# A change to a kernel

A Trainium2 kernel in Tile. Each change is traced through the code before it is run; then its result is given, and at the end why.

## The inputs

From the reference program:

~~~python
D_MODEL = 1024
BATCH = 1
SEQ = 1024
DEPTH = 1
RET_HEADS = 4
RET_QK_DIM = 128
RET_V_DIM = 256
RET_CHUNK = 128
RET_QK_W = RET_HEADS * RET_QK_DIM
RET_V_W = RET_HEADS * RET_V_DIM
NA_HEADS = 8
NA_HEAD_DIM = 64
NA_W = NA_HEADS * NA_HEAD_DIM
GRID_W = 64
NA_WIN_ROWS = 8
NA_WIN_COLS = 16
NA_Q_BLOCK_COLS = 16
NA_K_BLOCK_COLS = 32
NA_REL_ROWS = 2 * NA_WIN_ROWS - 1
NA_REL_COLS = 2 * NA_WIN_COLS - 1
D_FF = 2816
RMS_EPS = 1e-6
ROPE_BASE = 10000.0
NEG_INF = -1e30
MIX_SPLITS = (RET_QK_W, RET_QK_W, RET_V_W, RET_V_W, NA_W, NA_W, NA_W, D_MODEL, D_MODEL)
MIX_IN_W = sum(MIX_SPLITS)
kernel_name = "hybrid_retention_natten_macaron_block"
_drawn_inputs = setup_inputs
def setup_inputs(seed: int = 0) -> dict:
    key = jax.random.key(seed)
    ks = jax.random.split(key, 20)
    f32 = jnp.float32
    def w(k, shape, fan_in):
        return jax.random.normal(k, (DEPTH,) + shape, f32) * (fan_in ** -0.5)
    def gain(k):
        return 1.0 + 0.05 * jax.random.normal(k, (DEPTH, D_MODEL), f32)
    gamma0 = 1.0 - 2.0 ** (-5.0 - np.arange(RET_HEADS, dtype=np.float32))
    logit0 = jnp.asarray(np.log(gamma0 / (1.0 - gamma0)), f32)
    return {
        "x": jax.random.normal(ks[0], (BATCH, SEQ, D_MODEL), f32),
        "ffn1_pre_norm": gain(ks[1]),
        "ffn1_w_in": w(ks[2], (D_MODEL, 2 * D_FF), D_MODEL),
        "ffn1_w_out": w(ks[3], (D_FF, D_MODEL), D_FF),
        "ffn1_post_norm": gain(ks[4]),
        "mix_pre_norm": gain(ks[5]),
        "w_mix_in": w(ks[6], (D_MODEL, MIX_IN_W), D_MODEL),
        "ret_decay_fwd": logit0[None] + 0.1 * jax.random.normal(ks[7], (DEPTH, RET_HEADS), f32),
        "ret_decay_bwd": logit0[None] + 0.1 * jax.random.normal(ks[8], (DEPTH, RET_HEADS), f32),
        "na_rel_bias": 0.02 * jax.random.normal(ks[9], (DEPTH, NA_HEADS, NA_REL_ROWS, NA_REL_COLS), f32),
        "w_ret_out": w(ks[10], (RET_V_W, D_MODEL), RET_V_W),
        "w_na_out": w(ks[11], (NA_W, D_MODEL), NA_W),
        "w_mix_out": w(ks[12], (D_MODEL, D_MODEL), D_MODEL),
        "mix_post_norm": gain(ks[13]),
        "ffn2_pre_norm": gain(ks[14]),
        "ffn2_w_in": w(ks[15], (D_MODEL, 2 * D_FF), D_MODEL),
        "ffn2_w_out": w(ks[16], (D_FF, D_MODEL), D_FF),
        "ffn2_post_norm": gain(ks[17]),
    }
def setup_inputs(seed=0):
    import zlib
    import numpy as np
    out = dict(_drawn_inputs(seed))
    spreads = {}
    factors = {'na_rel_bias': 8.0, 'ffn2_post_norm': 3.635}
    for name, (base, spread) in spreads.items():
        noise = np.random.default_rng([zlib.crc32(name.encode()), seed]).standard_normal(out[name].shape)
        drawn = base * np.exp(spread * noise) if base else spread * noise
        out[name] = __import__('jax').numpy.asarray(drawn.astype(out[name].dtype))
    for name, factor in factors.items():
        out[name] = (out[name] * factor).astype(out[name].dtype)
    return out
~~~

## The kernel

This version passes the check below.

~~~python
from contextlib import ExitStack
import numpy as np
import concourse.bass as bass
import concourse.tile as tile
from concourse import mybir
from concourse.masks import make_identity
from concourse._compat import with_exitstack
F32 = mybir.dt.float32
F32R = mybir.dt.float32r
AF = mybir.ActivationFunctionType
ALU = mybir.AluOpType
AX = mybir.AxisListType
PSUM = bass.MemoryType.PSUM
DRAM = bass.MemoryType.DRAM
P = 128
D = 1024
S = 1024
KT = D // P
TT = S // P
DFF = 2816
FT = DFF // P
EPS = 1e-6
RH = 4
NHP = 4
KEY_OFF = (0, 8, 24, 32)
RET_SCALE = 128 ** -0.5
class Core:
    def __init__(self, tc, const, wpool, psum, dram):
        self.tc, self.nc = tc, tc.nc
        self.const, self.wpool, self.psum, self.dram = const, wpool, psum, dram
        nc = self.nc
        self.ident = const.tile([P, P], F32, name="ident")
        make_identity(nc, self.ident)
        self.mhalf = const.tile([P, 8], F32, name="mhalf")
        nc.gpsimd.memset(self.mhalf, -0.5)
        self.small = None
    def split(self, h, l, src, scale=None):
        nc = self.nc
        hf = h.bitcast(F32)
        if scale is None:
            nc.scalar.copy(h, src)
            nc.vector.tensor_tensor(l, src, hf, ALU.subtract)
        else:
            nc.scalar.activation(h, src, AF.Copy, scale=scale)
            nc.vector.scalar_tensor_tensor(l, src, scale, hf, op0=ALU.mult, op1=ALU.subtract)
    def store(self, dst, src):
        self.nc.gpsimd.dma_start(dst, src)
    def raw(self, src, n=D):
        raw = self.wpool.tile([P, D], F32, tag="wraw", name="wraw", bufs=3)
        self.nc.sync.dma_start(raw[:, :n], src)
        return raw
    def piece(self, src):
        h = self.wpool.tile([P, 512], F32R, tag="wh", name="wh", bufs=8)
        l = self.wpool.tile([P, 512], F32R, tag="wl", name="wl", bufs=8)
        self.split(h, l, src)
        return h, l
    def load_w(self, src):
        raw = self.raw(src)
        return [self.piece(raw[:, b * 512:(b + 1) * 512]) for b in range(2)]
    def mm3(self, ps, a, b, start, stop):
        mm = self.nc.tensor.matmul
        mm(ps, a[0], b[0], start=start, stop=False)
        mm(ps, a[0], b[1], start=False, stop=False)
        mm(ps, a[1], b[0], start=False, stop=stop)
    def bank(self, tag="ps", bufs=6):
        return self.psum.tile([P, 512], F32, tag=tag, name=tag, bufs=bufs)
    def rstd(self, ms, n):
        r = self.small.tile([P, 8], F32, tag="rstd", name="rstd", bufs=4)
        self.nc.gpsimd.tensor_tensor(r[:, :n], ms, self.mhalf[:, :n], ALU.pow)
        return r
    def norm_T(self, x, gain, t, pool, put):
        nc = self.nc
        xn = pool.tile([P, D], F32, tag="tmp", name="tmp", bufs=3)
        ss = self.small.tile([P, 2], F32, tag="ss", name="ss", bufs=4)
        nc.scalar.activation(xn, x, AF.Square, scale=1.0 / 32.0, accum_out=ss[:, 0:1])
        nc.vector.tensor_scalar(ss[:, 1:2], ss[:, 0:1], EPS, None, ALU.add)
        r = self.rstd(ss[:, 1:2], 1)
        nc.vector.scalar_tensor_tensor(xn, x, r[:, 0:1], gain, op0=ALU.mult, op1=ALU.mult)
        for g in range(2):
            pt = self.bank("pt", 2)
            for j in range(4):
                k = 4 * g + j
                nc.tensor.transpose(pt[:, j * P:(j + 1) * P], xn[:, k * P:(k + 1) * P], self.ident)
            put(t, g, pt.rearrange("p (k t) -> p k t", k=4))
    def proj_T(self, w, xop, nk, bank, h):
        for k in range(nk):
            ks = slice((k % 4) * P, (k % 4 + 1) * P)
            self.mm3(bank, [p[:, ks] for p in w[k // 4]], xop(k, h), k == 0, k == nk - 1)
    def out_proj(self, nk, lhs, wload, done, tail=2):
        for toks in ((0, 1, 2), (3, 4, 5), (6, 7)):
            banks = {t: [self.bank() for _ in range(2)] for t in toks}
            def one(t, k, a, w):
                for b in range(2):
                    self.mm3(banks[t][b], a[t], w[b], k == 0, k == nk - 1)
            for k in range(nk - tail):
                w, a = wload(k), lhs(k, toks)
                for t in toks:
                    one(t, k, a, w)
            last = [(k, lhs(k, toks), wload(k)) for k in range(nk - tail, nk)]
            for t in toks:
                for k, a, w in last:
                    one(t, k, a, w)
                done(t, banks[t])
class Filler:
    def __init__(self, gen):
        self.gen, self.marks = gen, set()
    def step(self):
        m = next(self.gen, "end")
        if m == "end":
            return False
        if m is not None:
            self.marks.add(m)
        return True
    def __call__(self, n):
        for _ in range(n):
            if not self.step():
                return
    def until(self, mark):
        while mark not in self.marks:
            assert self.step()
    def drain(self):
        while self.step():
            pass
class Ep:
    def __init__(self, c, pool, post, pre, half, resid, dst, put):
        self.c, self.pool, self.half, self.resid, self.dst, self.put = c, pool, half, resid, dst, put
        nc = c.nc
        self.post = pool.tile([P, D], F32, tag="gpost", name="gpost", bufs=1)
        nc.sync.dma_start(self.post, post)
        self.pre = None
        if pre is not None:
            self.pre = pool.tile([P, D], F32, tag="gpre", name="gpre", bufs=1)
            nc.sync.dma_start(self.pre, pre)
    def __call__(self, t, banks):
        c, nc = self.c, self.c.nc
        y = self.pool.tile([P, D], F32, tag="tmp", name="tmp", bufs=3)
        x = self.pool.tile([P, D], F32, tag="epx", name="epx", bufs=2)
        nc.sync.dma_start(x, self.resid(t))
        ss = c.small.tile([P, 3], F32, tag="ss3", name="ss3", bufs=4)
        f = 4.0 if self.half else 1.0
        for b in range(2):
            nc.scalar.activation(y[:, b * 512:(b + 1) * 512], banks[b], AF.Square,
                                 scale=(1.0 / 16.0 if self.half else 1.0 / 32.0), accum_out=ss[:, b:b + 1])
        nc.vector.tensor_scalar(ss[:, 2:3], ss[:, 0:1], ss[:, 1:2], f * EPS, ALU.add, ALU.add)
        r = c.rstd(ss[:, 2:3], 1)
        for b in range(2):
            bs = slice(b * 512, (b + 1) * 512)
            nc.vector.scalar_tensor_tensor(y[:, bs], banks[b], r[:, 0:1], self.post[:, bs],
                                           op0=ALU.mult, op1=ALU.mult)
        (nc.gpsimd if t < 6 else nc.vector).tensor_tensor(x, y, x, ALU.add)
        c.store(self.dst(t), x)
        if self.pre is not None:
            c.norm_T(x, self.pre, t, self.pool, self.put)
def plain_put(c, xop):
    def put(t, g, pt):
        ts = slice(t * P, (t + 1) * P)
        c.split(xop[0][g][:, :, ts], xop[1][g][:, :, ts], pt)
    return put
class Winograd:
    NAMES = ("a11", "a12", "a22", "s1", "s2", "s3", "s4")
    def __init__(self, c, pool, tmp):
        self.c, self.tmp = c, tmp
        self.op = {n: [pool.tile([P, 4, 512], F32R, name=f"{n}{q}") for q in "hl"] for n in self.NAMES}
    def part(self, n, ts):
        return [q[:, :, ts] for q in self.op[n]]
    def put(self, t, g, pt):
        c, nc = self.c, self.c.nc
        ts = slice((t % 4) * P, (t % 4 + 1) * P)
        if t < 4:
            c.split(*self.part(("a11", "a12")[g], ts), pt)
            return
        def tmp():
            return self.tmp.tile([P, 4, P], F32, tag="cmb", name="cmb", bufs=4)
        h1, l1 = [q.bitcast(F32) for q in self.part("a11", ts)]
        h2, l2 = [q.bitcast(F32) for q in self.part("a12", ts)]
        if g == 0:
            self.a21, self.s3 = tmp(), tmp()
            nc.scalar.copy(self.a21, pt)
            eng = nc.gpsimd if t < 6 else nc.vector
            eng.tensor_tensor(self.s3, h1, self.a21, ALU.subtract)
            eng.tensor_tensor(self.s3, self.s3, l1, ALU.add)
            return
        a21, s3 = self.a21, self.s3
        c.split(*self.part("a22", ts), pt)
        nc.vector.tensor_tensor(a21, pt, a21, ALU.add)
        c.split(*self.part("s3", ts), s3)
        nc.vector.tensor_tensor(s3, pt, s3, ALU.subtract)
        c.split(*self.part("s1", ts), a21)
        c.split(*self.part("s2", ts), s3)
        eng = nc.gpsimd if t < 7 else nc.vector
        eng.tensor_tensor(s3, h2, s3, ALU.subtract)
        eng.tensor_tensor(s3, s3, l2, ALU.add)
        c.split(*self.part("s4", ts), s3)
def xslice(xop):
    def f(k, h):
        s = slice(h * 512, (h + 1) * 512)
        return xop[0][k // 4][:, k % 4, s], xop[1][k // 4][:, k % 4, s]
    return f
class FfnIn:
    LEAD = 3
    def __init__(self, c, w_in, x, gd):
        self.c, self.w_in, self.x, self.gd = c, w_in, x, gd
        self.begun = []
    def product(self, a, b):
        bank = self.c.bank()
        ah, al = self.x.op[a]
        b = self.c.piece(b)
        for k in range(4):
            self.c.mm3(bank, [p[:, k * P:(k + 1) * P] for p in b], (ah[:, k], al[:, k]), k == 0, k == 3)
        return bank
    def lead(self):
        gs = [self.c.raw(self.w_in[i]) for i in range(self.LEAD)]
        self.begun = [(self.product("a11", g[:, :512]), self.product("a12", g[:, 512:])) for g in gs]
    def run(self, pool):
        c, nc = self.c, self.c.nc
        tt = nc.vector.tensor_tensor
        def tmp(tag, bufs):
            return pool.tile([P, 512], F32, tag=tag, name=tag, bufs=bufs)
        for i in range(FT):
            g, u = c.raw(self.w_in[i]), c.raw(self.w_in[FT + i])
            b11, b21, b12, b22 = g[:, :512], g[:, 512:], u[:, :512], u[:, 512:]
            t1, t2, t3, t4 = (tmp(f"t{n}", 1) for n in range(1, 5))
            c1, u2, u3 = tmp("c1", 2), tmp("u2", 2), tmp("u3", 2)
            gt = pool.tile([P, S], F32, tag="gt", name="gt", bufs=2)
            g0, g1 = gt[:, :512], gt[:, 512:]
            p1 = self.begun[i][0] if i < self.LEAD else self.product("a11", b11)
            nc.scalar.copy(c1, p1)
            tt(t1, b12, b11, ALU.subtract)
            tt(t2, b22, t1, ALU.subtract)
            p6 = self.product("s2", t2)
            tt(u2, p6, c1, ALU.add)
            p2 = self.begun[i][1] if i < self.LEAD else self.product("a12", b21)
            tt(c1, p2, c1, ALU.add)
            nc.scalar.activation(c1, c1, AF.Silu)
            tt(t3, b22, b12, ALU.subtract)
            p7 = self.product("s3", t3)
            tt(u3, p7, u2, ALU.add)
            p5 = self.product("s1", t1)
            tt(g1, p5, u3, ALU.add)
            tt(u2, p5, u2, ALU.add)
            tt(t4, b21, t2, ALU.subtract)
            p4 = self.product("a22", t4)
            tt(u3, p4, u3, ALU.add)
            nc.scalar.activation(u3, u3, AF.Silu)
            p3 = self.product("s4", b22)
            tt(g0, p3, u2, ALU.add)
            tt(g0, c1, g0, ALU.mult)
            tt(g1, u3, g1, ALU.mult)
            c.store(self.gd[i], gt)
def stream(c, pool, src):
    def lhs(k, toks):
        n = len(toks) * P
        raw = pool.tile([P, 384], F32, tag="graw", name="graw", bufs=2)
        h = pool.tile([P, 384], F32R, tag="gh", name="gh", bufs=3)
        l = pool.tile([P, 384], F32R, tag="gl", name="gl", bufs=3)
        c.nc.sync.dma_start(raw[:, :n], src(k)[:, toks[0] * P:toks[0] * P + n])
        c.split(h[:, :n], l[:, :n], raw[:, :n])
        return {t: (h[:, j * P:(j + 1) * P], l[:, j * P:(j + 1) * P]) for j, t in enumerate(toks)}
    return lhs
def na_core(c, pool, hp, d, bias, fill):
    nc = c.nc
    raw = [pool.tile([P, S], F32, tag=f"{n}raw", name=f"{n}raw", bufs=1) for n in "qk"]
    op = []
    for j, n in enumerate("qk"):
        nc.sync.dma_start(raw[j], d[f"n{n}"][hp])
        h = pool.tile([P, S], F32R, tag=f"{n}h", name=f"{n}h", bufs=1)
        l = pool.tile([P, S], F32R, tag=f"{n}l", name=f"{n}l", bufs=1)
        c.split(h, l, raw[j])
        op.append((h, l))
    (qh, ql), (kh, kl) = op
    ot = pool.tile([P, 16, 64], F32, tag="ot", name="ot", bufs=1)
    vop = {}
    def vload(cb):
        vr = pool.tile([P, 4, P], F32, tag="vraw", name="vraw", bufs=2)
        vh = pool.tile([P, 4, P], F32R, tag="vh", name="vh", bufs=2)
        vl = pool.tile([P, 4, P], F32R, tag="vl", name="vl", bufs=2)
        nc.sync.dma_start(vr, d["nvg"][cb][:, :, hp * P:(hp + 1) * P].rearrange("t p d -> p t d"))
        c.split(vh, vl, vr)
        vop[cb] = vh, vl
    def scores(rg, cb, bt):
        s = pool.tile([P, 2, 384], F32, tag="s", name="s", bufs=2)
        p = pool.tile([P, 2, 384], F32, tag="p", name="p", bufs=2)
        st = c.small.tile([P, 6], F32, tag="nast", name="nast", bufs=4)
        r0, off = 4 * rg, KEY_OFF[cb]
        qs = slice((rg * 4 + cb) * P, (rg * 4 + cb + 1) * P)
        for e in range(2):
            es = slice(64 * e, 64 * e + 64)
            bk = c.bank()[:, :384]
            bv = bk.rearrange("p (r c) -> p r c", c=32)
            def kv(t):
                return t[es].rearrange("p (r c) -> p r c", c=64)[:, r0:r0 + 12, off:off + 32]
            c.mm3(bv, (qh[es, qs], ql[es, qs]), (kv(kh), kv(kl)), True, True)
            nc.vector.tensor_tensor_reduce(s[:, e], bk, bt[:, e], scale=1.0, scalar=-3.0e38,
                                           op0=ALU.add, op1=ALU.max, accum_out=st[:, e:e + 1])
        nc.vector.tensor_scalar(st[:, 2:4], st[:, 0:2], -1.0, None, ALU.mult)
        for e in range(2):
            nc.scalar.activation(p[:, e], s[:, e], AF.Exp, bias=st[:, 2 + e:3 + e], accum_out=st[:, 4 + e:5 + e])
        rc = c.small.tile([P, 2], F32, tag="narc", name="narc", bufs=4)
        nc.vector.reciprocal(rc, st[:, 4:6])
        for e in range(2):
            nc.vector.tensor_scalar(p[:, e], p[:, e], rc[:, e:e + 1], None, ALU.mult)
        return p
    def flip(p):
        pth = pool.tile([P, 6, P], F32R, tag="pth", name="pth", bufs=2)
        ptl = pool.tile([P, 6, P], F32R, tag="ptl", name="ptl", bufs=2)
        for g in range(2):
            pt = c.bank("pt", 2)
            for j in range(3):
                i = 3 * g + j
                nc.tensor.transpose(pt[:, j * P:(j + 1) * P], p[:, i % 2, (i // 2) * P:(i // 2 + 1) * P], c.ident)
            c.split(pth[:, 3 * g:3 * g + 3], ptl[:, 3 * g:3 * g + 3],
                    pt[:, :384].rearrange("p (k t) -> p k t", k=3))
        return pth, ptl
    def values(rg, cb, pt):
        pth, ptl = pt
        po = c.bank()
        vh, vl = vop[cb]
        for k in range(3):
            c.mm3(po[:, :256].rearrange("p (e t) -> p e t", e=2), (vh[:, rg + k], vl[:, rg + k]),
                  (pth[:, 2 * k:2 * k + 2], ptl[:, 2 * k:2 * k + 2]), k == 0, k == 2)
        for e in range(2):
            es = slice(64 * e, 64 * e + 64)
            nc.scalar.copy(ot[es, 8 * rg:8 * rg + 8, 16 * cb:16 * cb + 16],
                           po[es, e * P:(e + 1) * P].rearrange("p (r c) -> p r c", c=16))
    fill(14)
    prev = None
    for var, units in ((0, ((0, 0),)), (3, ((1, 0),)), (1, ((0, 1), (0, 2))), (4, ((1, 1), (1, 2))),
                       (2, ((0, 3),)), (5, ((1, 3),))):
        bt = pool.tile([P, 2, 384], F32, tag="bt", name="bt", bufs=2)
        nc.sync.dma_start(bt, bias[hp, var])
        for rg, cb in units:
            if cb not in vop:
                vload(cb)
            p = scores(rg, cb, bt)
            fill(3)
            if prev:
                pt = flip(prev[2])
                fill(3)
                values(prev[0], prev[1], pt)
                fill(2)
            prev = rg, cb, p
    fill(4)
    pt = flip(prev[2])
    fill(3)
    values(prev[0], prev[1], pt)
    c.store(d["no"][hp], ot.rearrange("p r c -> p (r c)"))
class Decays:
    def __init__(self, c, pool, logits, tabs):
        nc = c.nc
        t = pool.tile([P, 8, 6], F32, name="dect")
        x = pool.tile([P, 8], F32, name="decx")
        nc.sync.dma_start(x, logits)
        a, e, z, w, s, lg = (t[:, :, i] for i in range(6))
        nc.vector.tensor_scalar(a, x, -1.0, None, ALU.mult)
        nc.vector.tensor_tensor(a, a, x, ALU.min)
        nc.scalar.activation(e, a, AF.Exp)
        nc.vector.tensor_scalar(w, e, 2.0, None, ALU.add)
        nc.vector.reciprocal(w, w)
        nc.vector.tensor_tensor(z, e, w, ALU.mult)
        nc.vector.tensor_tensor(w, z, z, ALU.mult)
        nc.vector.memset(s, 1.0 / 17.0)
        for n in (15, 13, 11, 9, 7, 5, 3, 1):
            nc.vector.tensor_tensor(s, s, w, ALU.mult)
            nc.vector.tensor_scalar(s, s, 1.0 / n, None, ALU.add)
        nc.vector.tensor_tensor(s, s, z, ALU.mult)
        nc.vector.tensor_scalar(lg, x, 0.0, None, ALU.min)
        nc.vector.scalar_tensor_tensor(lg, s, -2.0, lg, op0=ALU.mult, op1=ALU.add)
        self.lg = lg
        tb = pool.tile([P, 4], F32, name="dectb")
        nc.sync.dma_start(tb, tabs[:, 256:260])
        df = pool.tile([P, 2, P], F32, name="decd")
        nc.sync.dma_start(df.rearrange("p a b -> p (a b)"), tabs[:, :256])
        self.qd = pool.tile([P, 2, RH], F32, name="decq")
        self.kd = pool.tile([P, 2, RH], F32, name="deck")
        self.gc = pool.tile([P, 2, RH], F32, name="decg")
        self.dm = pool.tile([P, RH, P], F32, name="decm")
        for b in range(2):
            ls = lg[:, 4 * b:4 * b + 4]
            nc.vector.tensor_scalar(self.qd[:, b], ls, tb[:, b:b + 1], None, ALU.mult)
            nc.vector.tensor_scalar(self.kd[:, b], ls, tb[:, 2 + b:3 + b], None, ALU.mult)
            nc.vector.tensor_scalar(self.gc[:, b], ls, 128.0, None, ALU.mult)
        for h in range(RH):
            nc.vector.tensor_scalar(self.dm[:, h], df[:, 0], lg[:, h:h + 1], None, ALU.mult)
            nc.vector.scalar_tensor_tensor(self.dm[:, h], df[:, 1], lg[:, 4 + h:5 + h], self.dm[:, h],
                                           op0=ALU.mult, op1=ALU.add)
        for q in (self.qd, self.kd, self.gc, self.dm):
            nc.scalar.activation(q, q, AF.Exp)
        for q in (self.kd, self.dm):
            nc.vector.tensor_scalar(q, q, RET_SCALE, None, ALU.mult)
def ret_core(c, pool, h, d, dec, fill):
    nc = c.nc
    NC = TT
    ops = {}
    raw = {}
    for n in "qk":
        raw[n] = pool.tile([P, S], F32, tag=f"{n}raw", name=f"{n}raw", bufs=1)
        nc.sync.dma_start(raw[n], d[f"r{n}"][h])
        hh = pool.tile([P, S], F32R, tag=f"{n}h", name=f"{n}h", bufs=1)
        ll = pool.tile([P, S], F32R, tag=f"{n}l", name=f"{n}l", bufs=1)
        c.split(hh, ll, raw[n])
        ops[n] = hh, ll
    def vchunk(cc):
        vr = pool.tile([P, 256], F32, tag="vraw", name="vraw", bufs=2)
        vh = pool.tile([P, 256], F32R, tag="vh", name="vh", bufs=2)
        vl = pool.tile([P, 256], F32R, tag="vl", name="vl", bufs=2)
        nc.sync.dma_start(vr, d["rv"][cc][:, h * 256:(h + 1) * 256])
        c.split(vh, vl, vr)
        return vh, vl
    def kdec(b):
        kh = pool.tile([P, NC, P], F32R, tag="kdh", name="kdh", bufs=1)
        kl = pool.tile([P, NC, P], F32R, tag="kdl", name="kdl", bufs=1)
        for g in range(2):
            pt = c.bank("pt", 2)
            for j in range(4):
                nc.tensor.transpose(pt[:, j * P:(j + 1) * P], raw["k"][:, (4 * g + j) * P:(4 * g + j + 1) * P], c.ident)
            c.split(kh[:, 4 * g:4 * g + 4], kl[:, 4 * g:4 * g + 4],
                    pt.rearrange("p (k t) -> p k t", k=4), scale=dec.kd[:, b, h:h + 1])
        return kh, kl
    def update(b, kd, cc, v, old):
        up = c.bank()[:, :256]
        c.mm3(up, (kd[0][:, cc], kd[1][:, cc]), v, True, True)
        new = pool.tile([P, 256], F32, tag=f"st{b}", name=f"st{b}", bufs=2)
        if old is None:
            nc.scalar.copy(new, up)
        else:
            nc.vector.scalar_tensor_tensor(new, old, dec.gc[:, b, h:h + 1], up, op0=ALU.mult, op1=ALU.add)
        return new
    sbh = pool.tile([P, NC - 1, 256], F32R, tag="sbh", name="sbh", bufs=1)
    sbl = pool.tile([P, NC - 1, 256], F32R, tag="sbl", name="sbl", bufs=1)
    fill(8)
    kb = kdec(1)
    fill(4)
    st = None
    for cc in range(NC - 1, 0, -1):
        st = update(1, kb, cc, vchunk(cc), st)
        c.split(sbh[:, cc - 1], sbl[:, cc - 1], st)
        fill(2)
    kf = kdec(0)
    fill(4)
    def scores(cc):
        cs = slice(cc * P, (cc + 1) * P)
        sc = c.bank()[:, :P]
        c.mm3(sc, (ops["k"][0][:, cs], ops["k"][1][:, cs]), (ops["q"][0][:, cs], ops["q"][1][:, cs]), True, True)
        a = pool.tile([P, P], F32, tag="a", name="a", bufs=2)
        ah = pool.tile([P, P], F32R, tag="ah", name="ah", bufs=2)
        al = pool.tile([P, P], F32R, tag="al", name="al", bufs=2)
        nc.vector.tensor_tensor(a, sc, dec.dm[:, h], ALU.mult)
        c.split(ah, al, a)
        return ah, al
    def values(cc, a, st, sf):
        cs = slice(cc * P, (cc + 1) * P)
        v = vchunk(cc)
        q = ops["q"][0][:, cs], ops["q"][1][:, cs]
        cross = c.bank()
        if cc > 0:
            c.mm3(cross[:, :256], q, sf, True, True)
        if cc < NC - 1:
            c.mm3(cross[:, 256:], q, (sbh[:, cc], sbl[:, cc]), True, True)
        inner = c.bank()[:, :256]
        c.mm3(inner, a, v, True, True)
        if cc < NC - 1:
            st = update(0, kf, cc, v, st)
            sf = (pool.tile([P, 256], F32R, tag="sfh", name="sfh", bufs=2),
                  pool.tile([P, 256], F32R, tag="sfl", name="sfl", bufs=2))
            c.split(sf[0], sf[1], st)
        y = pool.tile([P, 256], F32, tag="y", name="y", bufs=2)
        yn = pool.tile([P, 256], F32, tag="yn", name="yn", bufs=2)
        if cc == 0:
            nc.scalar.activation(y, cross[:, 256:], AF.Copy, scale=dec.qd[:, 1, h:h + 1])
        else:
            nc.scalar.activation(y, cross[:, :256], AF.Copy, scale=dec.qd[:, 0, h:h + 1])
            if cc < NC - 1:
                nc.vector.scalar_tensor_tensor(y, cross[:, 256:], dec.qd[:, 1, h:h + 1], y, op0=ALU.mult, op1=ALU.add)
        nc.vector.tensor_tensor(y, inner, y, ALU.add)
        ss = c.small.tile([P, 2], F32, tag="ss", name="ss", bufs=4)
        nc.scalar.activation(yn, y, AF.Square, scale=1.0 / 16.0, accum_out=ss[:, 0:1])
        nc.vector.tensor_scalar(ss[:, 1:2], ss[:, 0:1], EPS, None, ALU.add)
        r = c.rstd(ss[:, 1:2], 1)
        nc.vector.tensor_scalar(yn, y, r[:, 0:1], None, ALU.mult)
        return yn, st, sf
    def store(cc, yn):
        cs = slice(cc * P, (cc + 1) * P)
        rg = pool.tile([P, 2, P], F32, tag="rg", name="rg", bufs=2)
        nc.sync.dma_start(rg, d["rg"][2 * h:2 * h + 2, :, cs].rearrange("k p t -> p k t"))
        pt = c.bank("pt", 2)
        for j in range(2):
            nc.tensor.transpose(pt[:, j * P:(j + 1) * P], yn[:, j * P:(j + 1) * P], c.ident)
        yt = pool.tile([P, 2, P], F32, tag="yt", name="yt", bufs=2)
        nc.vector.tensor_tensor(yt, pt[:, :256].rearrange("p (k t) -> p k t", k=2), rg, ALU.mult)
        c.store(d["ry"][2 * h:2 * h + 2, :, cs].rearrange("k p t -> p k t"), yt)
    st, sf, yn = None, None, None
    a = scores(0)
    fill(3)
    for cc in range(NC):
        nxt = scores(cc + 1) if cc < NC - 1 else None
        fill(2)
        prev, (yn, st, sf) = yn, values(cc, a, st, sf)
        fill(3)
        if prev is not None:
            store(cc - 1, prev)
        fill(2)
        a = nxt
    fill(4)
    store(NC - 1, yn)
@with_exitstack
def trunk_layer(ctx: ExitStack, tc, x, g1a, w1i, w1o, g1b, gma, wmt, wnv, wrv, logits, dtab, rope, bias,
                wro, wno, wmo, gmb, g2a, w2i, w2o, g2b, out):
    nc = tc.nc
    const = ctx.enter_context(tc.tile_pool(name="const", bufs=1))
    wpool = ctx.enter_context(tc.tile_pool(name="w", bufs=1))
    psum = ctx.enter_context(tc.tile_pool(name="psum", bufs=1, space=PSUM))
    dram = ctx.enter_context(tc.tile_pool(name="dram", bufs=1, space=DRAM))
    c = Core(tc, const, wpool, psum, dram)
    c.small = const
    def dt(name, shape):
        return dram.tile(shape, F32, name=name)
    gd = [[dt(f"g{n}_{i}", [P, S]) for i in range(FT)] for n in range(2)]
    x1, x2 = dt("x1", [S, D]), dt("x2", [S, D])
    d = {
        "nq": dt("nq", [NHP, P, S]), "nk": dt("nk", [NHP, P, S]), "nv": dt("nv", [16, 64, 512]), "nvg": dt("nvg", [4, 4, P, 512]),
        "no": dt("no", [NHP, P, S]), "rq": dt("rq", [RH, P, S]), "rk": dt("rk", [RH, P, S]),
        "rv": dt("rv", [TT, P, D]), "rg": dt("rg", [8, P, S]), "ry": dt("ry", [8, P, S]),
        "sr": dt("sr", [8, P, S]), "sn": dt("sn", [8, P, S]), "z": dt("z", [8, P, S]), "m": dt("m", [8, P, S]),
    }
    def rows(a):
        return lambda t: a[t * P:(t + 1) * P, :]
    def xtiles(pool, tag):
        return [[pool.tile([P, 4, S], F32R, tag=tag, name=tag, bufs=4) for _ in range(2)] for _ in range(2)]
    right, left = ExitStack(), ExitStack()
    def pool(stack, name, side="left"):
        return stack.enter_context(tc.tile_pool(name=name, bufs=1, side=side))
    gs = pool(left, "gs1")
    apool = pool(right, "a1", "right")
    with tc.tile_pool(name="norm1", bufs=1) as ep:
        wx = Winograd(c, apool, ep)
        g = ep.tile([P, D], F32, tag="gpre", name="gpre", bufs=1)
        nc.sync.dma_start(g, g1a)
        for t in range(TT):
            xt = ep.tile([P, D], F32, tag="epx", name="epx", bufs=2)
            nc.sync.dma_start(xt, x[t * P:(t + 1) * P, :])
            c.norm_T(xt, g, t, ep, wx.put)
        fin = FfnIn(c, w1i, wx, gd[0])
        fin.lead()
    with tc.tile_pool(name="fin1", bufs=1) as fp:
        fin.run(fp)
    right.close()
    xpool = pool(right, "xm", "right")
    xm = xtiles(xpool, "xm")
    with tc.tile_pool(name="ep1", bufs=1) as ep:
        c.out_proj(FT, stream(c, gs, lambda k: gd[0][k]), lambda k: c.load_w(w1o[k]),
                   Ep(c, ep, g1b, gma, True, rows(x), rows(x1), plain_put(c, xm)))
    left.close()
    xs = xslice(xm)
    y_stack = ExitStack()
    with tc.tile_pool(name="mix", bufs=1, side="right") as mix:
        def ev():
            return mix.tile([P, S], F32, tag="ev", name="ev", bufs=3)
        def proj(i, evict, dst):
            w = c.load_w(wmt[i])
            e = ev()
            for h in range(2):
                b = c.bank()
                for k in range(KT):
                    ks = slice((k % 4) * P, (k % 4 + 1) * P)
                    c.mm3(b, [p[:, ks] for p in w[k // 4]], xs(k, h), k == 0, k == KT - 1)
                    yield
                evict(e, b, h)
            c.store(dst, e)
        def vproj(src, groups, done):
            for toks in groups:
                banks = {t: c.bank() for t in toks}
                for k in range(KT):
                    if k % 2 == 0:
                        w = c.load_w(src[k // 2])
                    for t in toks:
                        tt = slice(t * P, (t + 1) * P)
                        c.mm3(banks[t], (xm[0][k // 4][:, k % 4, tt], xm[1][k // 4][:, k % 4, tt]),
                              w[k % 2], k == 0, k == KT - 1)
                        yield
                for t in toks:
                    done(t, banks[t])
        def act(func):
            def f(e, b, h):
                nc.scalar.activation(e[:, h * 512:(h + 1) * 512], b, func)
            return f
        def evict_nq(e, b, h):
            o = e[:, h * 512:(h + 1) * 512].rearrange("p (cb r c) -> p cb r c", cb=4, c=16)
            i = b.rearrange("p (r cb c) -> p cb r c", cb=4, c=16)
            for cb in range(4):
                nc.scalar.activation(o[:, cb], i[:, cb], AF.Copy, scale=0.125)
        def done_nv(t, b):
            e = ev()
            nc.scalar.copy(e[:, :512], b)
            c.store(d["nv"][2 * t:2 * t + 2].rearrange("r c d -> (r c) d"), e[:, :512])
        def done_rv(j):
            def f(t, b):
                e = ev()
                nc.scalar.copy(e[:, :512], b)
                c.store(d["rv"][t][:, j * 512:(j + 1) * 512], e[:, :512])
            return f
        cs = mix.tile([P, 2, S], F32, name="rope")
        nc.sync.dma_start(cs, rope)
        def rotary(e, b, h):
            hs = slice(h * 512, (h + 1) * 512)
            t = mix.tile([P, 512], F32, tag="rot", name="rot", bufs=2)
            nc.vector.tensor_tensor(e[:, hs], b, cs[:, 0, hs], ALU.mult)
            nc.vector.tensor_tensor(t[0:64], b[64:128], cs[64:128, 1, hs], ALU.mult)
            nc.vector.tensor_tensor(t[64:128], b[0:64], cs[0:64, 1, hs], ALU.mult)
            nc.vector.tensor_tensor(e[:, hs], e[:, hs], t, ALU.add)
        def products():
            yield from vproj(wnv, ((0, 1, 2), (3, 4, 5), (6, 7)), done_nv)
            for cb in range(4):
                nc.sync.dma_start(d["nvg"][cb].rearrange("t (r c) d -> (t r) c d", r=4),
                                  d["nv"][:, KEY_OFF[cb]:KEY_OFF[cb] + 32, :])
            for hp in range(NHP):
                yield from proj(16 + hp, evict_nq, d["nq"][hp])
                yield from proj(20 + hp, act(AF.Copy), d["nk"][hp])
                yield f"na{hp}"
            for j in range(2):
                yield from vproj(wrv[j], ((0, 1, 2), (3, 4, 5), (6, 7)), done_rv(j))
            for h in range(RH):
                yield from proj(h, rotary, d["rq"][h])
                yield from proj(4 + h, rotary, d["rk"][h])
                for j in range(2):
                    yield from proj(8 + 2 * h + j, act(AF.Silu), d["rg"][2 * h + j])
                yield f"ret{h}"
            for i in range(8):
                yield from proj(24 + i, act(AF.Sigmoid), d["sr"][i])
                yield from proj(32 + i, act(AF.Sigmoid), d["sn"][i])
        dec = Decays(c, mix, logits, dtab)
        fill = Filler(products())
        with tc.tile_pool(name="na", bufs=1) as na:
            for hp in range(NHP):
                fill.until(f"na{hp}")
                na_core(c, na, hp, d, bias, fill)
        with tc.tile_pool(name="ret", bufs=1) as ret:
            fill(12)
            for h in range(RH):
                fill.until(f"ret{h}")
                ret_core(c, ret, h, d, dec, fill)
        ypool = pool(y_stack, "y")
        def load_op(src, h, l):
            for k in range(4):
                raw = c.raw(src[k])
                c.split(h[:, k], l[:, k], raw)
                fill(10)
        yop = xtiles(ypool, "xy")
        for g in range(2):
            load_op(d["ry"][4 * g:4 * g + 4], yop[0][g], yop[1][g])
        fill.drain()
    right.close()
    gs = pool(right, "gs2", "right")
    ys = xslice(yop)
    with tc.tile_pool(name="o", bufs=1, side="right") as opool, tc.tile_pool(name="ro", bufs=1) as ro:
        oop = tuple((opool.tile([P, 4, S], F32R, name=f"o{q}"),) for q in "hl")
        os_ = xslice(oop)
        for i in range(8):
            w = c.load_w(wro[i])
            if i == 2:
                load_op(d["no"], oop[0][0], oop[1][0])
            z = ro.tile([P, S], F32, tag="z", name="z", bufs=4)
            nc.sync.dma_start(z, d["sr"][i])
            for h in range(2):
                hs = slice(h * 512, (h + 1) * 512)
                b = c.bank()
                c.proj_T(w, ys, KT, b, h)
                nc.vector.tensor_tensor(z[:, hs], b, z[:, hs], ALU.mult)
            c.store(d["z"][i], z)
        for i in range(8):
            if i % 2 == 0:
                w = c.load_w(wno[i // 2])
            m = ro.tile([P, S], F32, tag="m", name="m", bufs=4)
            nc.sync.dma_start(m, d["sn"][i])
            z = ro.tile([P, S], F32, tag="z", name="z", bufs=4)
            nc.sync.dma_start(z, d["z"][i])
            for h in range(2):
                hs = slice(h * 512, (h + 1) * 512)
                b = c.bank()
                c.proj_T(w[i % 2:], os_, 4, b, h)
                nc.vector.tensor_tensor(m[:, hs], b, m[:, hs], ALU.mult)
                nc.vector.tensor_tensor(m[:, hs], m[:, hs], z[:, hs], ALU.add)
            c.store(d["m"][i], m)
    y_stack.close()
    a_stack = ExitStack()
    apool = pool(a_stack, "a2", "right")
    with tc.tile_pool(name="ep2", bufs=1) as ep:
        wx = Winograd(c, apool, ep)
        c.out_proj(KT, stream(c, gs, lambda k: d["m"][k]), lambda k: c.load_w(wmo[k]),
                   Ep(c, ep, gmb, g2a, False, rows(x1), rows(x2), wx.put))
        fin = FfnIn(c, w2i, wx, gd[1])
        fin.lead()
    with tc.tile_pool(name="fin2", bufs=1) as fp:
        fin.run(fp)
    a_stack.close()
    with tc.tile_pool(name="ep3", bufs=1) as ep:
        c.out_proj(FT, stream(c, gs, lambda k: gd[1][k]), lambda k: c.load_w(w2o[k]),
                   Ep(c, ep, g2b, None, True, rows(x2), rows(out), None))
    left.close()
    right.close()
def _consts():
    f = np.float32
    i = np.arange(P)
    dtab = np.zeros((P, 260), f)
    dtab[:, :P] = np.maximum(i[None, :] - i[:, None], 0)
    dtab[:, P:256] = np.maximum(i[:, None] - i[None, :], 0)
    dtab[:, 256], dtab[:, 257], dtab[:, 258], dtab[:, 259] = i + 1, P - i, P - 1 - i, i
    inv = (f(1.0) / (f(10000.0) ** np.linspace(0.0, 1.0, 64, dtype=f))).astype(f)
    ang = (np.arange(S, dtype=f)[:, None] * inv[None, :]).astype(f).T
    cos, sin = np.cos(ang).astype(f), np.sin(ang).astype(f)
    rope = np.stack([np.concatenate([cos, cos]), np.concatenate([sin, -sin])], axis=1)
    return dtab, np.ascontiguousarray(rope)
def _bias_tiles(rel):
    out = np.empty((4, 6, P, 2, 384), np.float32)
    q = np.arange(P)
    k = np.arange(384)
    for rg in range(2):
        for v, cb in enumerate((0, 1, 3)):
            qr, qc = (8 * rg + q // 16)[:, None], (16 * cb + q % 16)[:, None]
            kr, kc = (4 * rg + k // 32)[None], (KEY_OFF[cb] + k % 32)[None]
            rs, ws = np.clip(qr - 4, 0, 8), np.clip(qc - 8, 0, 48)
            ok = (kr >= rs) & (kr < rs + 8) & (kc >= ws) & (kc < ws + 16)
            ri, ci = np.clip(kr - qr + 7, 0, 14), np.clip(kc - qc + 15, 0, 30)
            t = np.where(ok[None], rel[:, ri, ci], np.float32(-1e30))
            out[:, rg * 3 + v] = t.reshape(4, 2, P, 384).transpose(0, 2, 1, 3)
    return out
def _tiles_T(w, k):
    return np.ascontiguousarray(w.reshape(k, P, -1, P).transpose(2, 1, 0, 3).reshape(-1, P, k * P))
def kernel(**inputs):
    import concourse.bacc as _bacc
    from concourse.bass_utils import run_bass_kernel_spmd as _run
    a = {n: np.asarray(v)[0] for n, v in inputs.items()}
    def gain(n):
        return np.ascontiguousarray(np.broadcast_to(a[n][None], (P, D)))
    wm = a["w_mix_in"]
    wt = np.concatenate([wm[:, 0:1024], wm[:, 2048:4096], wm[:, 4608:6656]], axis=1)
    dtab, rope = _consts()
    logits = np.concatenate([a["ret_decay_fwd"], a["ret_decay_bwd"]])
    wno = _tiles_T(a["w_na_out"], 4).reshape(4, 2, P, 512).transpose(0, 2, 1, 3).reshape(4, P, D)
    arrays = [
        a["x"], gain("ffn1_pre_norm"), _tiles_T(a["ffn1_w_in"], KT), a["ffn1_w_out"].reshape(FT, P, D),
        gain("ffn1_post_norm"), gain("mix_pre_norm"), _tiles_T(wt, KT),
        wm[:, 4096:4608].reshape(4, 2, P, 512).transpose(0, 2, 1, 3).reshape(4, P, D),
        wm[:, 1024:2048].reshape(4, 2, P, 2, 512).transpose(3, 0, 2, 1, 4).reshape(2, 4, P, D), np.broadcast_to(logits[None], (P, 8)), dtab, rope,
        _bias_tiles(a["na_rel_bias"]), _tiles_T(a["w_ret_out"], KT), wno, a["w_mix_out"].reshape(KT, P, D),
        gain("mix_post_norm"), gain("ffn2_pre_norm"), _tiles_T(a["ffn2_w_in"], KT),
        a["ffn2_w_out"].reshape(FT, P, D), gain("ffn2_post_norm"),
    ]
    nc = _bacc.Bacc("TRN2", target_bir_lowering=False, num_devices=1)
    feeds, args = {}, []
    for i, v in enumerate(arrays):
        v = np.ascontiguousarray(v)
        feeds[f"in_{i}_dram"] = v
        args.append(nc.dram_tensor(f"in_{i}_dram", v.shape, mybir.dt.from_np(v.dtype), kind="ExternalInput").ap())
    args.append(nc.dram_tensor("out_0_dram", (S, D), F32, kind="ExternalOutput").ap())
    with tile.TileContext(nc) as tc:
        trunk_layer(tc, *args)
    r = _run(nc, [feeds], core_ids=[0])
    return r.results[0]["out_0_dram"].reshape(1, S, D)
~~~

## The check

Each version is built for the chip and then run in the instruction-level simulator with its race detector on. The run must end, and the outputs must be finite and agree with the reference within bounds. A version can fail by a data race, a semaphore race, a deadlock, NaN or inf, wrong values, a read of memory that it has not written, or a refusal by the build. The simulator fills memory that was never written with NaN and refuses most reads of bytes that still belong to an earlier tile. Tile gives a tile its slot at its first write; tiles of one tag take their slots in the order in which the code first writes them, while other ready work may be reordered; a deadlock over slots is found when the kernel is built.

## Change 1, to the kernel above

~~~diff
--- before.py
+++ after.py
@@ -86,17 +86,27 @@
         for k in range(nk):
             ks = slice((k % 4) * P, (k % 4 + 1) * P)
             self.mm3(bank, [p[:, ks] for p in w[k // 4]], xop(k, h), k == 0, k == nk - 1)
-    def out_proj(self, nk, lhs, wload, done, tail=2):
-        for toks in ((0, 1, 2), (3, 4, 5), (6, 7)):
+    def out_proj(self, nk, lhs, wload, done, groups=((0, 1, 2), (3, 4, 5), (6, 7)), tail=2, keep=0):
+        kept = {}
+        for gi, toks in enumerate(groups):
             banks = {t: [self.bank() for _ in range(2)] for t in toks}
+            order = list(range(nk))
+            if kept:
+                order = order[nk - keep:] + order[:nk - keep]
             def one(t, k, a, w):
                 for b in range(2):
-                    self.mm3(banks[t][b], a[t], w[b], k == 0, k == nk - 1)
-            for k in range(nk - tail):
-                w, a = wload(k), lhs(k, toks)
+                    self.mm3(banks[t][b], a[t], w[b], k == order[0], k == order[-1])
+            def weights(k):
+                w = kept[k] if k in kept else wload(k)
+                if gi == len(groups) - 2 and k >= nk - keep:
+                    kept[k] = w
+                return w
+            tl = tail if len(toks) > 1 else 0
+            for k in order[:nk - tl]:
+                w, a = weights(k), lhs(k, toks)
                 for t in toks:
                     one(t, k, a, w)
-            last = [(k, lhs(k, toks), wload(k)) for k in range(nk - tail, nk)]
+            last = [(k, lhs(k, toks), weights(k)) for k in order[nk - tl:]]
             for t in toks:
                 for k, a, w in last:
                     one(t, k, a, w)
@@ -197,9 +207,8 @@
         return xop[0][k // 4][:, k % 4, s], xop[1][k // 4][:, k % 4, s]
     return f
 class FfnIn:
-    LEAD = 3
-    def __init__(self, c, w_in, x, gd):
-        self.c, self.w_in, self.x, self.gd = c, w_in, x, gd
+    def __init__(self, c, w_in, x, gd, held, saved):
+        self.c, self.w_in, self.x, self.gd, self.held, self.saved = c, w_in, x, gd, held, saved
         self.begun = []
     def product(self, a, b):
         bank = self.c.bank()
@@ -208,9 +217,16 @@
         for k in range(4):
             self.c.mm3(bank, [p[:, k * P:(k + 1) * P] for p in b], (ah[:, k], al[:, k]), k == 0, k == 3)
         return bank
-    def lead(self):
-        gs = [self.c.raw(self.w_in[i]) for i in range(self.LEAD)]
-        self.begun = [(self.product("a11", g[:, :512]), self.product("a12", g[:, 512:])) for g in gs]
+    def lead(self, pool):
+        for i in range(self.saved + self.held):
+            g = self.c.raw(self.w_in[i])
+            ps = [self.product("a11", g[:, :512]), self.product("a12", g[:, 512:])]
+            if i < self.saved:
+                sb = [pool.tile([P, 512], F32, name=f"lead{i}{n}") for n in range(2)]
+                for a, b in zip(sb, ps):
+                    self.c.nc.scalar.copy(a, b)
+                ps = sb
+            self.begun.append(ps)
     def run(self, pool):
         c, nc = self.c, self.c.nc
         tt = nc.vector.tensor_tensor
@@ -223,13 +239,13 @@
             c1, u2, u3 = tmp("c1", 2), tmp("u2", 2), tmp("u3", 2)
             gt = pool.tile([P, S], F32, tag="gt", name="gt", bufs=2)
             g0, g1 = gt[:, :512], gt[:, 512:]
-            p1 = self.begun[i][0] if i < self.LEAD else self.product("a11", b11)
+            p1 = self.begun[i][0] if i < len(self.begun) else self.product("a11", b11)
             nc.scalar.copy(c1, p1)
             tt(t1, b12, b11, ALU.subtract)
             tt(t2, b22, t1, ALU.subtract)
             p6 = self.product("s2", t2)
             tt(u2, p6, c1, ALU.add)
-            p2 = self.begun[i][1] if i < self.LEAD else self.product("a12", b21)
+            p2 = self.begun[i][1] if i < len(self.begun) else self.product("a12", b21)
             tt(c1, p2, c1, ALU.add)
             nc.scalar.activation(c1, c1, AF.Silu)
             tt(t3, b22, b12, ALU.subtract)
@@ -529,7 +545,7 @@
     right, left = ExitStack(), ExitStack()
     def pool(stack, name, side="left"):
         return stack.enter_context(tc.tile_pool(name=name, bufs=1, side=side))
-    gs = pool(left, "gs1")
+    early = pool(left, "early")
     apool = pool(right, "a1", "right")
     with tc.tile_pool(name="norm1", bufs=1) as ep:
         wx = Winograd(c, apool, ep)
@@ -539,8 +555,9 @@
             xt = ep.tile([P, D], F32, tag="epx", name="epx", bufs=2)
             nc.sync.dma_start(xt, x[t * P:(t + 1) * P, :])
             c.norm_T(xt, g, t, ep, wx.put)
-        fin = FfnIn(c, w1i, wx, gd[0])
-        fin.lead()
+        fin = FfnIn(c, w1i, wx, gd[0], 3, 2)
+        fin.lead(early)
+    gs = pool(left, "gs1")
     with tc.tile_pool(name="fin1", bufs=1) as fp:
         fin.run(fp)
     right.close()
@@ -686,9 +703,10 @@
     with tc.tile_pool(name="ep2", bufs=1) as ep:
         wx = Winograd(c, apool, ep)
         c.out_proj(KT, stream(c, gs, lambda k: d["m"][k]), lambda k: c.load_w(wmo[k]),
-                   Ep(c, ep, gmb, g2a, False, rows(x1), rows(x2), wx.put))
-        fin = FfnIn(c, w2i, wx, gd[1])
-        fin.lead()
+                   Ep(c, ep, gmb, g2a, False, rows(x1), rows(x2), wx.put),
+                   groups=((0, 4, 1), (5, 2, 6), (3, 7)), tail=3)
+        fin = FfnIn(c, w2i, wx, gd[1], 3, 0)
+        fin.lead(None)
     with tc.tile_pool(name="fin2", bufs=1) as fp:
         fin.run(fp)
     a_stack.close()
~~~

### Trace

1. The hunks in order, without judgement.
 - `out_proj`: takes `groups`, `tail`, `keep`; adds `kept`, `order`, `weights(k)`, `tl`. Touches tag `ps`, `wh`/`wl` (8 slots each), `gh`/`gl` (3 each).
 - `FfnIn.__init__`: `LEAD` is replaced by `held` and `saved`.
 - `lead(pool)`: runs `saved + held` pairs of products; the first `saved` pairs are copied to SBUF tiles `lead{i}{n}`, the rest stay in PSUM.
 - `run`: the test for a begun pair becomes `i < len(self.begun)`.
 - `trunk_layer`, first FFN: new left pool `early`; `gs1` opens after `norm1` closes; call is `FfnIn(..., 3, 2)`.
 - `trunk_layer`, mix output: groups `((0, 4, 1), (5, 2, 6), (3, 7))`, `tail=3`; second FFN is `FfnIn(..., 3, 0)` with `lead(None)`.

2. `out_proj` with the defaults: `keep=0`, so `k >= nk - keep` means `k >= nk`, never true, and `kept` stays empty. `order` is `0..nk-1`. With `nk=22`, `tl=2`, the first loop runs k=0..19 and `last` holds 20 and 21. The start flag is at k=0 and stop at k=21, as before. Each bank gets its own first matmul with start. The default calls compute the same thing as before.

3. `tail=3` with `nk=8`: `last` holds k=5,6,7. That needs 3 `gh` and 3 `gl` slots of 3, and 6 `wh` and 6 `wl` of 8. The three `gh` tiles are released by matmuls whose other inputs are the same three tiles and those weights, so nothing in `last` needs a fourth slot. The next group's first `gh` waits for matmuls already in the code ahead of it. This fits exactly.

4. Space. Does `early` plus the moved `gs1` overflow? `early` is 4 tiles of 512 fp32: 8192 bytes. During `fin1`: Winograd operands 14 x 8192 = 114688; `early` 8192; `gs1` (2 x 1536 + 6 x 1536) = 12288; `fin1` (t1..t4 8192, c1/u2/u3 12288, gt 8192) = 28672. Sum 163840. The passing version's `ep2` phase holds 114688 + 12288 + (tmp 12288, epx 8192, gpost 4096, gpre 4096, cmb 8192 = 36864) = 163840. The const and `w` pools are the same in both phases. The totals match to the byte, so the peak does not grow. `norm1` holds 114688 + 8192 + 32768 = 155648, smaller.

5. Lifetimes of the lead tiles: they are written by `nc.scalar.copy(a, b)` in `lead` and read in `run` at i=0 and i=1 under `self.begun[i]`. The pool `early` sits in `left`, closed only after `ep1`. A ScalarE read of PSUM into fp32 SBUF is legal, and the later `tt(c1, p2, c1)` with both inputs in SBUF is legal too. Sound in isolation.

6. Banks in the first FFN. `bank()` is tag `ps`, 6 slots; tag `pt` has the other 2 of the 8 banks, so there is no seventh. Number the `ps` tiles from `lead`:
 - i=0: tiles 1, 2, copied to SBUF, free afterwards.
 - i=1: tiles 3, 4, likewise.
 - i=2: tiles 5, 6, held.
 - i=3: tiles 7, 8, held.
 - i=4: tiles 9, 10, held.
 After `lead`, tiles 5..10 occupy all six slots.

7. `run`, trip i=0. `p1 = self.begun[0][0]` is SBUF, so `nc.scalar.copy(c1, p1)` frees no bank. Then `p6 = self.product("s2", t2)` asks for tile 11. Question: what can release one of 5..10? Their only readers are in `run`: at i=2, `nc.scalar.copy(c1, p1)` reads tile 5 and `tt(c1, p2, c1)` reads tile 6; 7, 8 and 9, 10 are read at i=3 and i=4. In the old code trip 0 read tile 1 first and so gave `p6` its slot.

8. Could the i=2 copy be reordered ahead of `p6` of i=0? Its destination is the third `c1`, tag `c1` with `bufs=2`. The slots are held by the `c1` of i=0 and of i=1. The first is read by `tt(u2, p6, c1, ALU.add)` of i=0, which needs tile 11. The second is read by the same line of i=1, whose `p6` is a later `ps` tile than 11. So neither `c1` slot can be freed before tile 11 exists. The copies at i=3 and i=4 are later `c1` tiles still, and their turn comes after the third.

9. Could tile 11 be written before 5..10? Tiles of one tag are first written in code order, so no. The cycle closes: tile 11 waits for the release of 5; 5 waits for the copy into the third `c1`; that waits for the first `c1`; that waits for the reader of tile 11. No schedule avoids it. The finding is a deadlock over slots, met when the kernel is built.

10. The second FFN has `saved=0`, `held=3`: `begun[0]` is in PSUM, `copy(c1, p1)` frees a bank for `p6`, and the later pairs free two more each as trips pass. This is the old behaviour, with no cycle.

11. The permuted groups. Winograd `put` for t>=4 reads `a11`/`a12` at `t % 4`; order 0,4,1,5,2,6,3,7 writes 0 before 4, 1 before 5, 2 before 6, 3 before 7. `self.a21` and `self.s3` are set at g=0 and consumed at g=1 of the same t. That part holds.

12. `stream` was not changed: `src(k)[:, toks[0] * P:toks[0] * P + n]` loads consecutive columns, and slice j is given to `toks[j]`. For (0, 4, 1) the columns are 0..383, so token tile 4 gets the data of tile 1, and tile 1 the data of tile 2. For (5, 2, 6) columns 640..1023 are tiles 5, 6, 7, so tile 2 gets 6 and tile 6 gets 7. For (3, 7) tile 7 gets tile 4. The accesses stay in bounds, but the residual `rows(x1)` is taken by the true t, so five tiles would carry another tile's mixing output: finite and wrong.

13. Ranking. Two faults are certain: the slot cycle in the first FFN and the misassigned columns in the mix output. The second would show only in values after a run; the first stops the build, before anything is simulated. The expected first failure is the deadlock on tag `ps` at `p6` of trip 0.

Verdict before the run: it deadlocks (chance of passing: 2 in 100).

### Result

The version deadlocked.

~~~text
DeadlockException: Deadlock detected!
Tile c1_833 (needed by I-837, InstTensorCopy from kernel.py::243) is waiting for a slot of tag 'c1' (without tag= or offset=, a tile's tag is its name) of pool 'fin1' (bufs=2); all of that tag's slots are held by c1_605, c1_719.
Tile ps_612 (needed by I-617, InstMatmult from kernel.py::62) is waiting for a slot of tag 'ps' (without tag= or offset=, a tile's tag is its name) of pool 'psum' (bufs=6); all of that tag's slots are held by ps_484, ps_501, ps_520, ps_537, ps_556, ps_573.
Tile wh_786 (needed by I-788, InstTensorCopy from kernel.py::41) is waiting for a slot of tag 'wh' (without tag= or offset=, a tile's tag is its name) of pool 'w' (bufs=8); all of that tag's slots are held by wh_613, wh_634, wh_652, wh_672, wh_691, wh_727, wh_748, wh_766.
Tile wraw_939 (needed by I-940, InstDMACopy from kernel.py::50) is waiting for a slot of tag 'wraw' (without tag= or offset=, a tile's tag is its name) of pool 'w' (bufs=3); all of that tag's slots are held by wraw_713, wraw_825, wraw_827.
Tile t4_832 (needed by I-898, InstTensorTensor from kernel.py::257) is waiting for a slot of tag 't4' (without tag= or offset=, a tile's tag is its name) of pool 'fin1' (bufs=1); all of that tag's slots are held by t4_718.
If the tiles on a line above must be live at the same time, raise bufs= for their tag or give some of them another tag.
  line 773, in kernel: with tile.TileContext(nc) as tc:
~~~

## Trying a fix

Steps 7 to 9 found this: tile 11 is ps_612, barred by ps_484 to ps_573; the third c1 is c1_833, barred by c1_605 and c1_719. Trip 0 must hold PSUM; saved pairs belong in trips 3 and 4. Step 12's column fault in stream is mended too.

~~~diff
--- before.py
+++ after.py
@@ -210,5 +210,5 @@
     def __init__(self, c, w_in, x, gd, held, saved):
         self.c, self.w_in, self.x, self.gd, self.held, self.saved = c, w_in, x, gd, held, saved
-        self.begun = []
+        self.begun = {}
     def product(self, a, b):
         bank = self.c.bank()
@@ -219,13 +219,13 @@
         return bank
     def lead(self, pool):
-        for i in range(self.saved + self.held):
+        for i in [*range(self.held, self.held + self.saved), *range(self.held)]:
             g = self.c.raw(self.w_in[i])
             ps = [self.product("a11", g[:, :512]), self.product("a12", g[:, 512:])]
-            if i < self.saved:
+            if i >= self.held:
                 sb = [pool.tile([P, 512], F32, name=f"lead{i}{n}") for n in range(2)]
                 for a, b in zip(sb, ps):
                     self.c.nc.scalar.copy(a, b)
                 ps = sb
-            self.begun.append(ps)
+            self.begun[i] = ps
     def run(self, pool):
         c, nc = self.c, self.c.nc
@@ -270,5 +270,6 @@
         h = pool.tile([P, 384], F32R, tag="gh", name="gh", bufs=3)
         l = pool.tile([P, 384], F32R, tag="gl", name="gl", bufs=3)
-        c.nc.sync.dma_start(raw[:, :n], src(k)[:, toks[0] * P:toks[0] * P + n])
+        for j, t in enumerate(toks):
+            c.nc.sync.dma_start(raw[:, j * P:(j + 1) * P], src(k)[:, t * P:(t + 1) * P])
         c.split(h[:, :n], l[:, :n], raw[:, :n])
         return {t: (h[:, j * P:(j + 1) * P], l[:, j * P:(j + 1) * P]) for j, t in enumerate(toks)}
~~~

The lead computes pairs 3 and 4 first and copies them out, then leaves pairs 0, 1 and 2 in six banks. Trip 0 therefore frees a bank before p6, as in the passing kernel. The early pool keeps its four tiles, so the space total of step 4 stands. Per-token loads give each slice its own columns. The remaining risk is a hidden slot or ordering fault in the permuted groups with tail=3, where all three gh slots are in use. Chance of passing: 90 in 100.

The patched version passed the check.

The run confirms that the slot cycle is gone and the outputs agree; the patched version was not run on a chip. The patch cures the fault. The `stream` hunk was not tested alone, and it gives up the single load for each `k` and group in all three `out_proj` calls. "Trip 0 must hold PSUM" is too strong: with `held=2` and `saved=2` two `ps` slots would stay free, at the price of one begun pair. The message also lists c1_719, the `c1` of trip 1, as holding a slot, so the copy of trip 1 had been placed ahead of the blocked `p6`. By inference, not by a run, a pair of trip 1 left in PSUM could have freed a bank there.

## Why change 1 failed

Tiles of one tag are first written in code order, and each waits for a slot. This comes from the stated check; the message shows which tiles wait and which tiles hold the slots. When a loop starts with every slot of a tag held, the last use of some held tile must be able to run without the next tile of that tag. `LEAD = 3` also filled the tag, but trip 0 then read its own pair from PSUM, which protected the passing kernel.

On a chip. The build stops while the instructions are being ordered, so no program exists and nothing reaches a chip.

The trace in hindsight. The forecast of the trace was right. Steps 6 to 9 decided it, and the result settles the doubt of step 8, whether a later copy could slip ahead. The byte sums of step 4 recount to 163840 in both phases.

The second fault, step 12, was never run by itself: tiles 4, 1, 2, 6 and 7 would take the columns of 1, 2, 6, 7 and 4. The patched version does not have it: it loads each token tile from `src(k)[:, t * P:(t + 1) * P]`. Its pass also bears out step 3, that `tail=3` fits the three `gh` and `gl` slots, and step 11 on the permuted groups.

To carry over. When a change keeps results in PSUM across a phase and fills every slot of a tag, check that the last use of one of those held tiles can run without the next new tile of the same tag. It is enough that the first trip makes this use before it asks for the new tile; a use later in the code serves as well if nothing it needs, its output's slot included, waits on the new tile. When a token order is permuted, check that a loader of consecutive columns still matches it.
